# A change to a kernel

A Trainium2 kernel in raw Bass for eight cores. Each change is traced through the code before it is run; then its result is given, and at the end why.

## The inputs

From the reference program:

~~~python
D_MODEL = 1024
BATCH = 8
SEQ = 2048
DEPTH = 2
DEC_BATCH = 32
DEC_SEQ = 8
PAST_LEN = 8192
PAGE_SIZE = 128
N_A_LAYERS = DEPTH // 2
N_B_LAYERS = DEPTH - N_A_LAYERS
EPS = 1e-6
FFN_DIM = 2688
GLA_HEADS = 4
GLA_DK = D_MODEL // 2 // GLA_HEADS
GLA_DV = D_MODEL // GLA_HEADS
GLA_RANK = 16
GLA_TAU = 16.0
GLA_CHUNK = 64
GLA_QK = GLA_HEADS * GLA_DK
GLA_V = GLA_HEADS * GLA_DV
GLA_IN = 2 * GLA_QK + GLA_V + GLA_RANK + GLA_V
HEAD_DIM = 64
N_KV_HEADS = 4
HEADS_PER_GROUP = 4
DIL_GROUPS = ((128, 1), (512, 4), (2048, 16))
N_GROUPS = len(DIL_GROUPS)
N_Q_HEADS = N_GROUPS * HEADS_PER_GROUP
MAX_WINDOW = max(w for w, _ in DIL_GROUPS)
Q_BLOCK = 128
ROPE_THETA = 10000.0
kernel_name = 'yoco_gla_dilated_window_decoder_step'
def setup_inputs(seed: int = 0) -> dict:
    key = jax.random.key(seed)
    ks = jax.random.split(key, 19)
    def nrm(k, shape, scale):
        return jax.random.normal(k, shape, jnp.float32) * scale
    win_len = min(MAX_WINDOW, PAST_LEN)
    return {
        'x_prompt': nrm(ks[0], (BATCH, SEQ, D_MODEL), 1.0),
        'x_sample': nrm(ks[1], (DEC_BATCH, DEC_SEQ, D_MODEL), 1.0),
        'state_gla': nrm(ks[2], (N_A_LAYERS, DEC_BATCH, GLA_HEADS, GLA_DK, GLA_DV), 0.5),
        'cache_k_win': nrm(ks[3], (DEC_BATCH, win_len, N_KV_HEADS, HEAD_DIM), 1.0),
        'cache_v_win': nrm(ks[4], (DEC_BATCH, win_len, N_KV_HEADS, HEAD_DIM), 1.0),
        'norm_gains': 1.0 + nrm(ks[5], (DEPTH, 3, D_MODEL), 0.05),
        'ffn_w_in': nrm(ks[6], (DEPTH, 2, D_MODEL, 2 * FFN_DIM), D_MODEL ** -0.5),
        'ffn_w_out': nrm(ks[7], (DEPTH, 2, FFN_DIM, D_MODEL), FFN_DIM ** -0.5),
        'gla_w_in': nrm(ks[8], (N_A_LAYERS, D_MODEL, GLA_IN), D_MODEL ** -0.5),
        'gla_w_gate2': nrm(ks[9], (N_A_LAYERS, GLA_RANK, GLA_QK), GLA_RANK ** -0.5),
        'gla_b_gate': 2.0 + nrm(ks[10], (N_A_LAYERS, GLA_QK), 0.5),
        'gla_out_norm': 1.0 + nrm(ks[11], (N_A_LAYERS, GLA_DV), 0.05),
        'gla_w_out': nrm(ks[12], (N_A_LAYERS, GLA_V, D_MODEL), GLA_V ** -0.5),
        'kv_norm': 1.0 + nrm(ks[13], (D_MODEL,), 0.05),
        'kv_w': nrm(ks[14], (D_MODEL, 2 * N_KV_HEADS * HEAD_DIM), D_MODEL ** -0.5),
        'k_norm': 1.0 + nrm(ks[15], (HEAD_DIM,), 0.05),
        'attn_w_q': nrm(ks[16], (N_B_LAYERS, D_MODEL, N_Q_HEADS * HEAD_DIM), D_MODEL ** -0.5),
        'q_norm': 1.0 + nrm(ks[17], (N_B_LAYERS, HEAD_DIM), 0.05),
        'attn_w_out': nrm(ks[18], (N_B_LAYERS, N_Q_HEADS * HEAD_DIM, D_MODEL), (N_Q_HEADS * HEAD_DIM) ** -0.5),
    }
~~~

## The kernel

This version passes the check below. Parts that the changes do not touch are left out, as marked.

~~~python
import numpy as np
import concourse.bass as bass
import concourse.mybir as mybir
from concourse.bass_utils import run_bass_kernel_spmd
F32 = mybir.dt.float32
BF16 = mybir.dt.bfloat16
AF = mybir.ActivationFunctionType
ALU = mybir.AluOpType
AX = mybir.AxisListType
PE, ACT, DVE, PL, SP = ENGS = ("pe", "act", "dve", "pool", "sp")
EPS = 1e-6
QSC = float(128 ** -0.5)
NF = 21
NV0 = 10
# ... lines 15 to 20 stand in the diff
B_ONE, B_ID, B_BD, B_RM, B_M2, B_MG2, B_MS, B_SMK, B_MN, B_SC, B_END = 0, 128, 256, 384, 512, 1024, 1152, 1184, 1208, 1304, 1816
A_SQ, A_G, A_SCS, A_END = 0, 4, 68, 196
GCOL = {"f0": 0, "gla": 8, "f1": 16, "kv": 48, "f2": 24, "q": 32, "f3": 40}
FORM = ("f0", "f1", "f2", "f3")
NORM = {"f0": 0, "gla": 1, "f1": 2, "kv": 3, "f2": 3, "q": 4, "f3": 5}
AFTER = (1, 3, 4, 6)
def every(start, n, step=1):
    return slice(start, start + (n - 1) * step + 1, step)
def width(t):
    return 32 if t == SMP else 512
def c_act(n):
    return 0.19 + n * 0.00084
def c_dve(n, rate=1):
    return 0.16 + n / (960.0 * rate)
def c_mm(count, n):
    return count * max(n / 2400.0 + 0.0026, 0.0265)
class Plan:
    DMA_BW = 315e3
    DMA_LAT = 3.2
# ... lines 40 to 43 left out
    def __init__(self):
        self.order = {e: [] for e in ENGS}
        self.value = {}
        self.count = {}
        self.end = {}
        self.on = {}
# ... lines 50 to 54 left out
    def ready(self, eng, after, idle=True):
        t = self.free[eng] if idle else 0.0
        for a in after:
            if a in self.end and not (eng == PE and self.on[a] == PE):
                t = max(t, self.end[a])
        return t
    def place(self, step):
        eng, name, cost, after, nbytes, shape, sem = step
        t0 = self.ready(eng, after)
# ... lines 64 to 68 left out
        if nbytes:
            self.dma_free = max(self.dma_free, t0 + cost) + nbytes / self.DMA_BW
            end = self.dma_free + self.DMA_LAT
        else:
            end = t0 + cost + (0.25 if eng == PE else 0.12)
        self.order[eng].append(name)
        self.count[sem] = self.count.get(sem, 0) + (16 if nbytes else 1)
        self.value[name] = (sem, self.count[sem])
        self.end[name] = end
        self.on[name] = eng
    def spawn(self, gen, rank, base=None):
        self.seq += 1
        self.live.append([rank, self.seq, gen, None, None, base or (lambda: 0), None])
    def urgency(self, th):
        eng, _, _, after, _, shape, _ = th[3]
        rank = th[0] + th[5]()
        if eng == PE and shape != FULL:
            if shape == self.shape:
                rank -= 50
            elif sum(t[3] is not None and t[3][5] == shape and self.ready(PE, t[3][3]) <= self.free[PE] for t in self.live) < 2 \
                    and self.free[PE] < self.ready(PE, after):
                rank += 100
        if eng in (ACT, DVE):
            return (self.ready(eng, after, False) + self.FAVOUR * rank, th[1])
        return (-1e9 + rank, th[1])
    def begin(self, th):
        eng, _, _, after, _, _, _ = th[3]
        t = self.ready(eng, after)
        if eng == PE and th[5]() == -20:
            for a in after:
                if a[0] == "w":
                    t = max(t, self.end[a] + self.ROOM)
        return t
    def run(self):
        while self.live:
            self.live.sort(key=lambda h: (h[0] + h[5](), h[1]))
            moved = False
            for th in list(self.live):
                while th[3] is None:
                    if th[4] is not None:
# ... lines 109 to 121 left out
                    else:
                        eng, name, cost, after, nbytes, shape, sem, own = item
                        if own and th[6] is not None:
                            after = after + [th[6]]
                        th[3] = (eng, name, cost, after, nbytes, shape, sem)
            cands = [(self.begin(th), th) for th in self.live if th[3] is not None]
# ... lines 128 to 136 left out
def do(eng, name, cost, after=(), nbytes=0, shape=FULL, sem=None, own=True):
    return (eng, name, cost, list(after), nbytes, shape, sem or SEM_OF[name[0]], own)
def need(cond):
    return ("need", cond)
class Stock:
# ... lines 142 to 144 left out
        self.at, self.before = {}, {}
    def time(self, i):
        return max([self.plan.end[a] for a in self.by[i]], default=0.0)
    def get(self, user, n=1, cls=None, limit=99):
        def take():
# ... lines 150 to 152 left out
            for _ in range(n):
                i = min(self.idle, key=lambda i: (self.time(i), i))
                self.idle.remove(i)
                got.append(i)
            self.held[cls] = self.held.get(cls, 0) + n
            self.at[user] = got
            self.before[user] = [a for i in got for a in self.by[i]]
            return True
        yield need(take)
        return self.at[user]
    def put(self, i, by, cls=None):
        self.by[i] = tuple(by)
        self.idle.append(i)
        self.held[cls] -= 1
class Unit:
    def __init__(self, src, n, users, uid):
        self.src, self.n, self.left, self.uid = src, n, users, uid
# ... lines 170 to 175 stand in the diff
for sem_, kinds_ in {
    "pe_norm": "ns nb n0", "pe_ffn_in": "fa fg fu f4", "pe_ffn_out": "fo", "pe_gate": "lr ga", "pe_gla_v": "gv", "pe_gla_qk": "gq kt",
    "pe_rec": "ra rk ro", "pe_gla_r": "gr e3", "pe_gla_o": "go", "pe_kv": "kk kvv", "pe_rope": "p4 p5", "pe_q": "qq",
    "pe_scores": "as xs", "pe_pv": "ap xp", "pe_oproj": "op", "pe_smp": "h6 so ss",
    "act_sq": "sq", "act_rs": "r1 r2", "act_ffn": "s1 s2 s3 h1 h2 h3", "act_gate": "gl g1 g2 g3 g4", "act_copy": "vca kca",
    "act_rec": "sb rc uf", "act_r": "z1 z2 z3 e1 e4 e5", "act_rope": "p1 p2 p6 p8 pb vf", "act_exp": "ax xe", "act_on": "ao xo", "act_n": "n1 n2",
    "act_smp": "sc sx wm",
    "dve_sq": "sqd sa", "dve_h": "ha", "dve_ffn": "m1 m2 h4 h5 h7", "dve_x": "ev", "dve_gate": "gs gd q1 q2", "dve_copy": "vcd kcd dk",
    "dve_rec": "rm ru", "dve_r": "z4 z5 z6 e2", "dve_rope": "p3 p7 p9 pa vg", "dve_mask": "am xm", "dve_z": "az xz", "dve_q": "nq",
    "dve_smp": "sk su", "dve_once": "one neg zv qs", "pool_once": "zk zu zs zd", "pool_z": "zz",
}.items():
    for kind_ in kinds_.split():
        SEM_OF[kind_] = sem_
class Memory:
    def __init__(self, nc):
        def din(name, shape):
            return nc.dram_tensor(name, list(shape), F32, kind="ExternalInput").ap()
        def dout(name, shape):
            return nc.dram_tensor(name, list(shape), F32, kind="ExternalOutput").ap()
# ... lines 195 to 197 left out
        self.st_in = din("st", [16, 128, 256])
        self.ck = din("ck", [4, 128, 3328])
        self.cv = din("cv", [4, 128, 3328])
        self.wfi = din("wfi", [4 * NF, 128, 2048])
        self.wfo = din("wfo", [32, 128, 2688])
        self.wgl = din("wgl", [16, 128, 2048])
        self.wlr = din("wlr", [128, 256])
        self.gg2 = din("gg2", [128, 512])
        self.wkv = din("wkv", [2, 128, 2048])
        self.wqd = din("wqd", [3, 128, 2048])
        self.wod = din("wod", [4, 128, 1536])
        self.cbd = din("cbd", [128, B_END])
        self.cfd = din("cfd", [128, A_END])
        self.rpd = din("rpd", [4, 2, 128, 512])
        self.rsd = din("rsd", [128, 64])
        self.y_p = dout("y_p", [4, 128, 4096])
        self.y_s = dout("y_s", [128, 256])
        self.stp_o = dout("stp", [4, 128, 256])
        self.sts_o = dout("sts", [16, 128, 256])
        self.kp_o = dout("kp", [2, 128, 2048])
# ... lines 218 to 223 stand in the diff
        self.SM = A("SM", [128, 8], F32)
        self.WLR = A("WLR", [128, 8, 32], BF16)
        self.WG2 = A("WG2", [128, 512], BF16)
        self.U = A("U", [128, 4, 256], F32)
        self.Sbf = A("Sbf", [128, 4, 256], BF16)
        self.KT = A("KT", [128, 2, 2048], BF16)
        self.Vg0 = A("Vg0", [128, NV0, 256], BF16)
        self.Vg1 = A("Vg1", [128, 3, 4, 256], BF16)
        self.Vg2 = A("Vg2", [128, 16, 256], BF16)
        PST = nc.alloc_psum_tensor("pst", [128, 8, 512], F32)
        self.PS = [PST[:, b, :] for b in range(8)]
        xb = [A("x%d" % i, [128, 8, 512], F32) for i in range(2)]
        hb = [A("h%d" % i, [128, 8, 512], BF16) for i in range(2)]
        rb = [A("r%d" % i, [128, 11264], BF16) for i in range(2)]
        pb = A("pb", [128, NPB, 512], F32)
# ... lines 239 to 256 left out
        self.prod = [r[:, 0:NF * width(t)].rearrange("p (j n) -> p j n", j=NF) for t, r in enumerate(self.R)]
        self.cell = [r[:, 0:8192].rearrange("p (h c w) -> p h c w", h=4, c=4) for r in self.R[:4]]
        self.of = [r[:, 0:8192].bitcast(F32).rearrange("p (h c f w) -> p h c f w", h=4, c=4, f=2) for r in self.R[:4]]
# ... lines 260 to 264 left out
        self.Z = [r[:, 9216:11264].bitcast(F32).rearrange("p (c n) -> p c n", c=2) for r in self.R[:4]] \
            + [rsb[:, 768:896].bitcast(F32).rearrange("p (c n) -> p c n", c=2)]
        self.P = [[hb[t % 2][:, 2 * k:2 * k + 2, :].rearrange("p a n -> p (a n)") for k in range(4)] for t in range(4)]
        KA, KB = self.KT[:, 0, 512:2048], self.KT[:, 1, 512:2048]
        self.s_qT = KB[:, 0:128].rearrange("p (h n) -> p h n", h=4)
        self.s_kT = KB[:, 128:256].rearrange("p (h n) -> p h n", h=4)
        self.s_kd = KB[:, 256:384].rearrange("p (h n) -> p h n", h=4)
        self.s_vv = KA[:, 0:1024]
        self.s_ktok = KA[0:32, 1024:1536].rearrange("p (h w) -> p h w", h=4)
        self.s_kms = KB[:, 384:896].rearrange("p (h w) -> p h w", h=4)
        self.s_am = KB[:, 896:1024].rearrange("p (h w) -> p h w", h=4)
        self.s_glr = KB[:, 1024:1056]
        self.s_oT = rsb[:, 0:512].bitcast(F32).rearrange("p (m n) -> p m n", m=8)
        self.s_uT = rsb[:, 512:768].rearrange("p (m n) -> p m n", m=8)
        self.s_vf = rsb[0:32, 0:512].bitcast(F32)
        self.s_q = rsb[:, 0:384].rearrange("p (c h n) -> p c h n", c=6, h=2)
# ... lines 281 to 291 stand in the diff
                add("fi%d" % f, j, M.wfi[f * NF + j], 2048)
            for m in range(8):
                add("fo%d" % f, m, M.wfo[f * 8 + m], 2688)
                if (t, f) == (3, 3) and m % 2 == 0:
                    order[0].append(order[1].pop())
        ffn(0)
        for gi, kind in enumerate(("v", "qk", "r", "o")):
            for i in range(4):
                add(kind, i, M.wgl[gi * 4 + i], 2048)
            if t == 0 and kind == "qk":
                for s in range(4):
                    add("S0", s, M.st_in[s * 4:(s + 1) * 4].rearrange("h p d -> p h d"), 2048, 1)
                    add("S0b", s, None, 1024, 1)
        ffn(1)
        for i in range(2):
            add("kv", i, M.wkv[i], 2048)
        ffn(2)
        for i in range(3):
            add("wq", i, M.wqd[i], 2048)
        if t == 0:
            for s in range(4):
                add("ck", s, M.ck[s], 3328, 1)
                add("cv", s, M.cv[s], 3328, 1)
        for i in range(4):
            add("wo", i, M.wod[i], 1536)
        ffn(3)
    return units, order
def sq_of(t, n, m):
    return ("sqd" if (t, n) == (0, 0) and m % 2 else "sq", t, n, m)
def prod_of(t, f, j):
    return ("h7", f, j // 4 * 4) if t == SMP and f and j < NF - 1 else ("m2", t, f, j)
def gate_of(t, f, j):
    if t == SMP:
        return ("fu", t, f, j), ("fu", t, f, j)
    return (("fa", t, f, 7), ("fa", t, f, 7)) if j == 0 else (("fg", t, f, j), ("fu", t, f, j))
class Work(Plan):
# ... lines 328 to 333 stand in the diff
        self.flips = 0
        self.engine_of = {}
        self.stored = [0] * 4
    def did(self, *name):
        return name in self.end
    def rank(self, t):
        if t == SMP:
            return lambda: -20
        if t % 2:
            return lambda: 10
        return lambda: 0 if self.prog[0] - self.prog[1] <= 2048 * LEADS[t // 2][self.stage[t]] else 20
    def stock(self, t):
        return self.spool if t == SMP else self.pool
    def either(self):
        self.flips ^= 1
        return ACT if self.flips else DVE
    def use(self, t, kind, i):
        u = self.units[(0 if t == SMP else t, kind, i)]
        yield need(lambda: u.ready)
        if t != SMP:
            self.prog[t % 2] += u.n
        return u
    def leave(self, u, *names):
        u.ends.extend(names)
        u.left -= 1
    def weights(self, ring):
        live, off = [], 0
        yield need(lambda: self.did("x", 0, 3))
        for k, u in enumerate(self.lists[ring]):
            if off + u.n > RING or u.uid[1] == "ck":
                off = 0
# ... lines 365 to 371 stand in the diff
            u.over = [o for _, _, o in over]
            t, kind, i = u.uid
            u.gates = []
            if kind == "fi0" and t == 0 and i < 2:
                u.gates = [("x", 0, (1, 3)[i])]
            elif kind == "fi0" and t == 1 and i < 4:
                ahead = self.units[(0, "fi0", (14, 16, 18, 20)[i])]
                yield need(lambda: ahead.ready)
# ... lines 380 to 392 stand in the diff
            after = []
            if prev is not None:
                after = [("y", prev, m) for m in (2 * q, 2 * q + 1)]
                yield need(lambda: all(a in self.end for a in after))
            if t == SMP:
                yield need(lambda: self.did("c0"))
            if t == 1:
                u = self.units[(0, "fi0", (5, 7, 9, 11)[q])]
                yield need(lambda: u.ready)
                after = [u.name]
            yield do(ACT if t == 0 and q % 2 else SP, ("x", t, q), 0.1, after, width(t) * 1024, sem="x%s_%d" % ("s" if t == SMP else t % 2, q))
        if t == 0:
            self.spawn(self.squares(t, range(0, 8, 2)), -1, self.rank(t))
            self.spawn(self.squares(t, range(1, 8, 2)), -1, self.rank(t))
        else:
            if t == SMP:
# ... lines 409 to 414 left out
    def square(self, t, n, m):
        w = width(t)
        src = ("x", t, 0 if t == SMP else m // 2) if n == 0 else ("ev", t, n, m)
        sq = sq_of(t, n, m)
        yield do(DVE if sq[0] == "sqd" else ACT, sq, c_dve(w) if sq[0] == "sqd" else c_act(w), [src], own=False)
# ... lines 420 to 427 left out
    def factor(self, t, n):
        w = width(t)
        if (t, n) == (0, 0):
# ... lines 431 to 433 left out
            for m in range(8):
                yield need(lambda: sq_of(0, 0, m) in self.end)
# ... lines 436 to 450 left out
    def apply(self, t, s, free=True):
# ... lines 452 to 459 left out
        self.spawn(go(), -2, self.rank(t))
# ... lines 461 to 463 left out
    def ffn(self, t, f):
        n, s = width(t), FORM[f]
        pool = self.stock(t)
        def post(j):
            g, up = gate_of(t, f, j)
            yield from pool.get(("ffn", t, f, j), 1, (t % 2, "ffn"), 4)
            key = ("fi", t, f, j)
# ... lines 471 to 494 left out
        if four:
            for j in range(0, NF - 1, 4):
                us = []
                for z in range(4):
                    us.append((yield from self.use(t, "fi%d" % f, j + z)))
# ... lines 500 to 504 left out
                self.spawn(post4(j), -3, self.rank(t))
        for j in ([NF - 1] if four else range(NF)):
            u = yield from self.use(t, "fi%d" % f, j)
            key = ("fi", t, f, j)
# ... lines 509 to 520 left out
            self.spawn(post(j), -3, self.rank(t))
        yield need(lambda: all(prod_of(t, f, j) in self.end for j in range(14)))
        for m in range(8):
            u = yield from self.use(t, "fo%d" % f, m)
            key = ("fo", t, f, m)
            yield from self.banks.get(key)
            for q in range(3):
                js = range(7 * q, 7 * q + 7)
                yield need(lambda: all(prod_of(t, f, j) in self.end for j in js))
                yield do(PE, ("fo", t, f, m, q), c_mm(7, n), [prod_of(t, f, j) for j in js] + [u.name] + self.banks.before[key])
            self.leave(u, ("fo", t, f, m, 2))
            self.spawn(self.add_fo(t, f, m), -4, self.rank(t))
    def add_fo(self, t, f, m):
        n = AFTER[f]
        yield do(DVE, ("ev", t, n, m), c_dve(width(t)), [("fo", t, f, m, 2)])
        self.banks.put(self.banks.at[("fo", t, f, m)][0], [("ev", t, n, m)])
        if n == 6:
            yield do(SP, ("y", t, m), 0.1, [], width(t) * 512, sem="y%s_%d" % ("s" if t == SMP else t % 2, m))
# ... lines 539 to 544 left out
    def lowrank(self, t):
        yield from self.banks.get(("lr", t))
        for q in range(2):
            yield need(lambda: all(self.did("ha", t, "gla", kt) for kt in range(4 * q, 4 * q + 4)))
            yield do(PE, ("lr", t, q), 0.02 + c_mm(1, width(t)), [("ha", t, "gla", 4 * q + 3)] + self.banks.before[("lr", t)], shape=QCOLS)
    def gla(self, t):
# ... lines 551 to 568 left out
        self.spawn(gate(), -5, self.rank(t))
# ... lines 570 to 574 left out
        for hp in range(2):
# ... lines 576 to 579 left out
            for c in range(4):
# ... lines 581 to 583 left out
                self.spawn(vpost(hp, c, self.either()), -3, self.rank(t))
# ... lines 585 to 602 left out
        for hd in range(4):
            u = yield from self.use(t, "qk", hd)
# ... lines 605 to 609 left out
            self.spawn(qkpost(hd), -4, self.rank(t))
            if hd % 2:
                self.spawn(self.recur(t, hd // 2), -5, self.rank(t))
# ... lines 613 to 639 left out
        self.spawn(squares_out(), -5, self.rank(t))
        for hd in range(4):
            u = yield from self.use(t, "r", hd)
            for f in range(2):
# ... lines 644 to 646 left out
                self.spawn(rpost(hd, f), -4, self.rank(t))
            self.leave(u, ("gr", t, hd, 1))
        yield need(lambda: all(self.did("z6", t, m // 2, m % 2) for m in range(8)))
        for q in range(4):
            u = yield from self.use(t, "o", q)
            for z in range(2):
# ... lines 653 to 655 left out
                self.spawn(self.add_lin(t, 2, 2 * q + z, key), -4, self.rank(t))
            self.leave(u, ("go", t, q, 1))
    def recur(self, t, hp):
# ... lines 659 to 661 left out
        yield need(lambda: all(("k", t, hd) in self.engine_of and self.engine_of["k", t, hd] in self.end for hd in hs))
        for c in range(4):
            yield need(lambda: ("v", t, hp, c) in self.engine_of and self.engine_of["v", t, hp, c] in self.end)
# ... lines 665 to 677 left out
        if t == 3:
            yield do(ACT, ("uf", hp), 2 * c_act(256))
            yield do(SP, ("st", hp), 0.1, [], 262144, sem="stp%d" % hp)
    def gla_s(self):
# ... lines 682 to 708 left out
        for hd in range(4):
            u = yield from self.use(t, "qk", hd)
# ... lines 711 to 727 left out
        for s in range(4):
# ... lines 729 to 740 left out
            yield do(SP, ("sd", s), 0.1, [], 524288, sem="sts%d" % s)
            self.leave(us, ("sd", s), ("sc", s))
# ... lines 743 to 764 left out
        for q in range(4):
            u = yield from self.use(t, "o", q)
            for z in range(2):
# ... lines 768 to 770 left out
                self.spawn(self.add_lin(t, 2, 2 * q + z, key), -4, self.rank(t))
            self.leave(u, ("go", t, q, 1))
    def tables(self, t, which):
# ... lines 774 to 776 left out
        for z in range(2):
            yield do(SP, ("tb", t, which, z), 0.1, self.pool.before[("tab", t, which)], 262144, sem="tab%d%d" % (t % 2, z))
    def rotate(self, t, w, bank, b, limit, write):
# ... lines 780 to 785 left out
        yield do(DVE, ("p3", t, w), c_dve(n), [("tb", t, which, 0)])
# ... lines 787 to 792 left out
        yield do(DVE, ("p7", t, w), c_dve(n), [("p5", t, w), ("tb", t, which, 1)])
# ... lines 794 to 800 left out
        pool.put(a, [("pb", t, w), ("ko", t, w)] if w < 2 else [("pa", t, w)], (t % 2, "rope"))
# ... lines 802 to 807 left out
    def kv(self, t):
        n, bk = width(t), self.banks
        left = [2]
        def kpost(w):
            def write():
# ... lines 813 to 815 left out
                yield do(SP, ("ko", t, w), 0.1, [], n * 512, sem="ko%s%d" % ("s" if t == SMP else t % 2, w))
            yield from self.rotate(t, w, ("kk", t, 7), bk.at[("kk", t)][w], 3, write)
            left[0] -= 1
            if left[0] == 0:
                self.give_tables(t, 0, (0, 1))
        u = yield from self.use(t, "kv", 0)
        yield from bk.get(("kk", t), 2)
        for kt in range(8):
            yield need(lambda: self.did("ha", t, "kv", kt))
            yield do(PE, ("kk", t, kt), c_mm(2, n), [("ha", t, "kv", kt), u.name] + bk.before[("kk", t)])
        for w in range(2):
            self.spawn(kpost(w), -4, self.rank(t))
        self.leave(u, ("kk", t, 7))
        u = yield from self.use(t, "kv", 1)
        for bp in range(1 if t == SMP else 2):
            yield from bk.get(("kvv", t, bp))
            yield do(PE, ("kvv", t, bp), c_mm(8 if t == SMP else 16, 256), [u.name] + bk.before[("kvv", t, bp)])
            self.spawn(self.vpost(t, bp), -4, self.rank(t))
        self.leave(u, ("kvv", t, bp))
    def vpost(self, t, bp):
        bk, n = self.banks, width(t)
        if t == SMP:
# ... lines 838 to 840 left out
            yield do(SP, ("vo", t, bp), 0.1, [("vf", t, bp)], 32768, sem="vs", own=False)
# ... lines 842 to 846 left out
        yield do(SP, ("vo", t, bp), 0.1, [("vf", t, bp)], 262144, sem="vo%d%d" % (t % 2, bp), own=False)
        self.pool.put(self.pool.at[("vf", t, bp)][0], [("vo", t, bp)], (t % 2, "vf"))
        self.stored[t] += 1
        if self.stored[t] == 2:
            yield do(PL, ("v1", t), 1.0, [("vo", t, 0), ("vo", t, 1)], 524288, sem="vg1%d" % (t % 2))
            yield do(PL, ("v2", t), 1.0, [("vo", t, 0), ("vo", t, 1)], 524288, sem="vg2%d" % (t % 2))
    def queries(self, t):
        n, bk = width(t), self.banks
        left = [6]
        def qpost(w):
# ... lines 857 to 860 left out
            left[0] -= 1
            if left[0] == 0:
                self.give_tables(t, 1, range(2, 8))
        if t == SMP:
            yield do(DVE, ("qs",), 0.2, [("fo", t, 2, 7, 2)])
        for q in range(3):
            u = yield from self.use(t, "wq", q)
# ... lines 868 to 871 left out
            for z in range(2):
                self.spawn(qpost(2 + 2 * q + z), -4, self.rank(t))
            self.leave(u, ("qq", t, q, 7))
    def attention(self, t):
        bk = self.banks
        yield do(PL, ("zz", t), 2.0, [("fo", t, 2, 7, 2)])
        left = [12]
        def worker(slot):
            for i in range(slot, 12, 4):
# ... lines 881 to 897 left out
                left[0] -= 1
        yield need(lambda: self.did("v2", t) and self.did("pb", t, 0) and self.did("pb", t, 1))
        for s in range(4):
            self.spawn(worker(s), -5 + 0.1 * s, self.rank(t))
        yield need(lambda: left[0] == 0)
# ... lines 903 to 910 left out
    def project(self, t):
        n, bk = width(t), self.banks
        for q in range(4):
            u = yield from self.use(t, "wo", q)
            for z in range(2):
# ... lines 916 to 918 left out
                self.spawn(self.add_lin(t, 5, 2 * q + z, key), -4, self.rank(t))
            self.leave(u, ("op", t, q, 1))
    def attention_s(self):
        t, bk = SMP, self.banks
        for s in range(4):
            uk, uv = (yield from self.use(t, "ck", s)), (yield from self.use(t, "cv", s))
            if s == 0:
                yield need(lambda: all(self.did("pa", t, w) for w in range(8)) and self.did("pb", t, 0) and self.did("pb", t, 1))
# ... lines 927 to 939 left out
    def tile(self, t):
        yield from self.load_x(t)
        yield need(lambda: self.did("c0"))
        yield from self.norm(t, "f0")
        yield from self.ffn(t, 0)
        yield need(lambda: self.did("c4"))
# ... lines 946 to 954 left out
        self.apply(t, "kv", False)
        yield from self.kv(t)
# ... lines 957 to 968 left out
    def prologue(self):
        def landed(j):
            u = self.units[(0, "fi0", j)]
            return need(lambda: u.ready)
        yield do(DVE, ("one",), 0.2)
        yield do(ACT, ("wm",), 1.5)
        yield need(lambda: self.did("x", 0, 3))
        yield do(SP, ("c0",), 0.1, [], A_END * 512, sem="c0")
        yield do(PL, ("zk",), 2.4)
        yield do(PL, ("zu",), 2.0)
        yield do(PL, ("zs",), 1.0)
        yield do(PL, ("zd",), 0.2)
        yield landed(16)
        yield do(PL, ("c1",), 1.0, [], (B_END - B_ID) * 512, sem="c1")
        yield landed(18)
        yield do(PL, ("c2",), 1.0, [], 262144, sem="c2")
        yield do(PL, ("c3",), 1.0, [], 131072, sem="c3")
        yield do(SP, ("c4",), 0.1, [], 32768, sem="c4")
        yield do(DVE, ("neg",), 0.1)
        yield do(DVE, ("zv",), 0.4)
# ... lines 989 to 994 stand in the diff
        self.run()
        return self
class Waits:
    def __init__(self, e):
        self.e, self.seen = e, {}
    def wait_ge(self, sem, value):
        if self.seen.get(sem.name, 0) < value:
            self.seen[sem.name] = value
            self.e.wait_ge(sem, value)
def counters(nc, W):
    sems = {s: nc.alloc_semaphore(s) for s in W.count}
    dmas = {W.value[n][0] for n in W.order[SP] + [n for e in ENGS for n in W.order[e] if n[0] in ("x", "w", "v1", "v2", "c1", "c2", "c3")]}
    def D(*name):
        s, v = W.value[name]
        return sems[s], v
    def I(*name):
        s, _ = W.value[name]
        return sems[s], 16 if s in dmas else 1
    return sems, D, I
def tensor_program(e, M, W, D, I):
    w = Waits(e)
    PS, bank, before = M.PS, W.banks.at, W.banks.before
# ... lines 1017 to 1019 left out
    def unit(t, kind, i):
        u = W.units[(0 if t == SMP else t, kind, i)]
# ... lines 1022 to 1024 left out
    def mm(out, pairs, start=True, stop=True):
        last = len(pairs) - 1
        for i, (l, r) in enumerate(pairs):
            ins = e.matmul(out, lhsT=l, rhs=r, start=(start and i == 0), stop=(stop and i == last))
        return ins
    def nb(k):
        if k == 0:
            w.wait_ge(*D("one"))
        for _ in range((72, 12, 46)[k]):
# ... lines 1034 to 1047 left out
    def halves(t, f, j):
        bs = bank["fi", t, f, j]
        return (PS[bs[0]], PS[bs[1]]) if t != SMP else (PS[bs[0]][:, 0:32], PS[bs[0]][:, 32:64])
    def fa(t, f, kt):
        v = unit(t, "fi%d" % f, 0).rearrange("p (kt c) -> p kt c", kt=8)
        if kt == 0:
            free(("fi", t, f, 0))
        w.wait_ge(*D("ha", t, FORM[f], kt))
        for z, out in enumerate(halves(t, f, 0)):
            ins = mm(out, [(v[:, kt, z * 128:(z + 1) * 128], M.h[t][:, kt, :])], kt == 0, kt == 7)
        ins.then_inc(*I("fa", t, f, kt))
    def fg(t, f, j, z=0):
        v = unit(t, "fi%d" % f, j).rearrange("p (kt c) -> p kt c", kt=8)
        if z == 0:
            free(("fi", t, f, j))
# ... lines 1063 to 1066 left out
    def f4(f, j):
        vs = [unit(SMP, "fi%d" % f, j + z).rearrange("p (kt c) -> p kt c", kt=8) for z in range(4)]
# ... lines 1069 to 1081 left out
    def fo(t, f, m, q):
        v = unit(t, "fo%d" % f, m).rearrange("p (kt c) -> p kt c", kt=NF)
        if q == 0:
            free(("fo", t, f, m))
# ... lines 1086 to 1088 left out
        mm(PS[bank["fo", t, f, m][0]][:, 0:width(t)], [(v[:, j, :], M.prod[t][:, j, :]) for j in js], q == 0, q == 2).then_inc(*I("fo", t, f, m, q))
# ... lines 1090 to 1121 left out
    def gq(t, hd, z):
        v = unit(t, "qk", hd).rearrange("p (kt c) -> p kt c", kt=8)
# ... lines 1124 to 1165 left out
    def ro(t, hp, c):
# ... lines 1167 to 1170 left out
        elif t:
# ... lines 1172 to 1236 left out
    def kk(t, kt):
        v = unit(t, "kv", 0).rearrange("p (kt c) -> p kt c", kt=8)
        if kt == 0:
            free(("kk", t))
        w.wait_ge(*D("ha", t, "kv", kt))
        for z, b in enumerate(bank["kk", t]):
            ins = mm(PS[b][:, 0:width(t)], [(v[:, kt, z * 128:(z + 1) * 128], M.h[t][:, kt, :])], kt == 0, kt == 7)
        ins.then_inc(*I("kk", t, kt))
    def kvv(t, bp):
        v = unit(t, "kv", 1).rearrange("p (kt c) -> p kt c", kt=8)
# ... lines 1247 to 1269 left out
    def qq(t, q, kt):
        v = unit(t, "wq", q).rearrange("p (kt c) -> p kt c", kt=8)
# ... lines 1272 to 1274 left out
        for z, b in enumerate(bank["qq", t, q]):
# ... lines 1276 to 1285 left out
    def scores(t, i):
# ... lines 1287 to 1293 left out
        if g < 2:
            for bi, (k0, st, _) in enumerate(key_blocks(t, i)):
                for jj in range(2):
                    for hp in range(2):
                        ins = e.matmul(PS[bs[hp]][:, bi * 256 + jj * 128:bi * 256 + jj * 128 + 128],
                                       lhsT=M.KT[hp * 64:hp * 64 + 64, jj, every(k0, 128, st)],
# ... lines 1300 to 1310 left out
    def pv(t, i):
# ... lines 1312 to 1318 left out
        elif g == 1:
# ... lines 1320 to 1322 left out
        if g < 2:
# ... lines 1324 to 1326 left out
            for bi, (_, _, V) in enumerate(kbs):
# ... lines 1328 to 1370 left out
    def xp(s):
# ... lines 1372 to 1380 left out
        first = True
        for (blk, g, qs) in M.s_blocks:
            for jj in range(2):
                e.matmul(ov[:, :, jj, g, qs], lhsT=V3[:, blk, jj * 128:(jj + 1) * 128], rhs=P4[:, :, jj, g, qs],
                         start=first, stop=False, skip_group_check=True)
                first = False
# ... lines 1387 to 1391 left out
    def op(t, q, z):
        v = unit(t, "wo", q).rearrange("p (kt c) -> p kt c", kt=6)
# ... lines 1394 to 1397 left out
    kinds = {"nb": nb, "n0": n0, "ns": ns, "fa": fa, "fg": fg, "fu": fu, "f4": f4, "h6": h6, "fo": fo, "lr": lr, "ga": ga, "gv": gv, "gq": gq,
             "kt": kt, "ra": ra, "rk": rk, "ro": ro, "so": so, "ss": ss, "e3": e3, "gr": gr, "go": go, "kk": kk, "kvv": kvv, "p4": p4, "p5": p5,
             "qq": qq, "as": scores, "ap": pv, "xs": xs, "xp": xp, "op": op}
    for name in W.order[PE]:
        kinds[name[0]](*name[1:])
def scalar_program(e, M, W, D, I):
# ... lines 1404 to 1434 left out
    def s1(t, f, j):
        vacant(t, ("ffn", t, f, j))
        w.wait_ge(*D(*gate_of(t, f, j)[0]))
        act(buf(t, ("ffn", t, f, j)), PS[bank["fi", t, f, j][0]][:, 0:width(t)], AF.Exp, -1.0).then_inc(*I("s1", t, f, j))
# ... lines 1439 to 1458 left out
    def gl(t):
        w.wait_ge(*D("lr", t, 1))
        if t == SMP:
            w.wait_ge(*D("zk"))
            e.copy(out=M.s_glr, in_=PS[bank["lr", t][0]][:, 0:32]).then_inc(*I("gl", t))
        else:
            vacant(t, ("glr", t))
            e.copy(out=buf(t, ("glr", t))[:, 0:256].bitcast(BF16), in_=PS[bank["lr", t][0]]).then_inc(*I("gl", t))
# ... lines 1467 to 1490 left out
    def vca(t, hp, c):
        w.wait_ge(*D("gv", t, hp, c, 1))
        p = PS[bank["gv", t, hp, c][0]]
        if t == SMP:
            w.wait_ge(*D("zk"))
            ins = e.copy(out=M.s_vv[0:32, hp * 512:(hp + 1) * 512], in_=p[0:32, :])
        else:
            ins = e.copy(out=M.cell[t][:, 2 * hp:2 * hp + 2, c, 256:512], in_=p.rearrange("p (a w) -> p a w", a=2))
        ins.then_inc(*I("vca", t, hp, c))
    def kca(t, hd):
        w.wait_ge(*D("kt", t, hd))
        e.copy(out=M.ktok[t][:, hd, :, :], in_=PS[bank["kt", t, hd][0]].bitcast(BF16)[:, 0:512].rearrange("p (c w) -> p c w", c=4)).then_inc(*I("kca", t, hd))
# ... lines 1503 to 1508 left out
        ins.then_inc(*I("sb", t, hp, c))
    def rc(t, hp, c):
        w.wait_ge(*D("ro", t, hp, c))
        e.copy(out=M.of[t][:, 2 * hp:2 * hp + 2, c, :, :].rearrange("p a f w -> p a (f w)"),
               in_=PS[bank["ro", t, hp, c][0]].rearrange("p (a w) -> p a w", a=2)).then_inc(*I("rc", t, hp, c))
    def uf(hp):
        w.wait_ge(*D("ru", 3, hp, 3))
        for hd in (2 * hp, 2 * hp + 1):
            ins = e.mul(M.U[:, hd, :], M.U[:, hd, :], M.dec[3][:, hd, 3:4])
        ins.then_inc(*I("uf", hp))
    def sc(s):
        us, ub = W.units[(0, "S0", s)], W.units[(0, "S0b", s)]
        w.wait_ge(*D(*us.name))
        for o in ub.over:
            if o.name:
                w.wait_ge(*D(*o.name))
            for name in o.ends:
                w.wait_ge(*D(*name))
        e.copy(out=ub.ap.rearrange("p (h w) -> p h w", h=4), in_=us.ap.bitcast(F32).rearrange("p (h w) -> p h w", h=4)).then_inc(*I("sc", s))
    def sx(s):
        w.wait_ge(*D("so", s))
        e.copy(out=M.s_oT[:, :, s * 8:s * 8 + 8], in_=PS[bank["so", s][0]][:, 0:64].rearrange("p (m n) -> p m n", m=8)).then_inc(*I("sx", s))
    s_sq = M.spb[:, 8:10, :].rearrange("p a n -> p (a n)").bitcast(BF16)
    def e1(t, k):
        if t == SMP:
            for s in range(4):
                w.wait_ge(*D("sx", s))
            if k:
                w.wait_ge(*D("e3", t, 0))
            act(s_sq.rearrange("p (h n) -> p h n", h=4), M.s_oT[:, k::2, :], AF.Square, 1.0 / 16).then_inc(*I("e1", t, k))
        else:
            vacant(t, ("sqo", t, k))
            w.wait_ge(*D("rc", t, k // 2, 3))
            act(buf(t, ("sqo", t, k)).bitcast(BF16), M.of[t][:, k].rearrange("p c f w -> p (c f w)"), AF.Square, 1.0 / 16).then_inc(*I("e1", t, k))
    def e4(t, hd=None):
        if t == SMP:
# ... lines 1545 to 1589 left out
    def p2(t, r):
        n = width(t)
        w.wait_ge(*D("c0"))
# ... lines 1593 to 1601 left out
    def pb(t, r):
# ... lines 1603 to 1610 left out
        e.copy(out=dst, in_=buf(t, ("rope", t, r), 1)).then_inc(*I("pb", t, r))
    def vf(t, bp):
        w.wait_ge(*D("kvv", t, bp))
        if t == SMP:
            ins = e.copy(out=M.s_vf, in_=PS[bank["kvv", t, bp][0]][0:32, 0:256])
        else:
            vacant(t, ("vf", t, bp))
            ins = e.copy(out=buf(t, ("vf", t, bp)), in_=PS[bank["kvv", t, bp][0]])
# ... lines 1619 to 1631 left out
    def ao(t, i):
        w.wait_ge(*D("ap", t, i))
        p = PS[bank["ap", t, i][0]]
        if i < 8:
            cols = every(128 * i, 128) if i < 4 else every(i - 4, 128, 4)
            g = i // 4
            ins = e.copy(out=M.On[t][:, 2 * g:2 * g + 2, cols], in_=p[:, 0:256].rearrange("p (a w) -> p a w", a=2))
        else:
            o = p[:, 0:256].rearrange("p (a r w) -> p a r w", a=2, r=4)
            for jj in range(2):
                ins = e.copy(out=M.On[t][:, 4 + jj, :].rearrange("p (i r) -> p r i", r=16)[:, 4 * (i - 8):4 * (i - 8) + 4, :], in_=o[:, jj])
# ... lines 1643 to 1657 left out
    def xo(s):
# ... lines 1659 to 1661 left out
        for hp in range(2):
            rows = slice(64 * hp, 64 * hp + 64)
            ins = e.copy(out=On[rows, :, :, 8 * s:8 * s + 8], in_=ov[rows, hp])
        ins.then_inc(*I("xo", s))
    kinds = {"wm": wm, "x": x, "sq": sq, "r1": r1, "r2": r2, "s1": s1, "s2": s2, "s3": s3, "h1": h1, "h2": h2, "h3": h3, "gl": gl, "g1": g1, "g2": g2,
             "g3": g3, "g4": g4, "vca": vca, "kca": kca, "sb": sb, "rc": rc, "uf": uf, "sc": sc, "sx": sx, "e1": e1, "e4": e4, "e5": e5, "z1": z1,
             "z2": z2, "z3": z3, "p1": p1, "p2": p2, "p6": p6, "p8": p8, "pb": pb, "vf": vf, "ax": ax, "ao": ao, "n1": n1, "n2": n2, "xe": xe, "xo": xo}
    for name in W.order[ACT]:
        kinds[name[0]](*name[1:])
def vector_program(e, M, W, D, I):
# ... lines 1672 to 1684 left out
    def neg():
        w.wait_ge(*D("c0"))
# ... lines 1687 to 1699 left out
    def ha(t, s, m):
        w.wait_ge(*D("c0"))
# ... lines 1702 to 1706 left out
    def m1(t, f, j):
        w.wait_ge(*D("s3", t, f, j))
        b = buf(t, ("ffn", t, f, j))
        tt(b, b, PS[bank["fi", t, f, j][0]][:, 0:width(t)], ALU.mult).then_inc(*I("m1", t, f, j))
    def m2(t, f, j):
        w.wait_ge(*D("m1", t, f, j))
        w.wait_ge(*D(*gate_of(t, f, j)[1]))
        up = PS[bank["fi", t, f, j][0]][:, 32:64] if t == SMP else PS[bank["fi", t, f, j][1]]
# ... lines 1715 to 1722 left out
    def h7(f, j):
        w.wait_ge(*D("h6", f, j))
        if f == 2:
            w.wait_ge(*D("vo", SMP, 0))
        e.tensor_copy(out=M.prod[SMP][:, j:j + 4, :].rearrange("p a n -> p (a n)"), in_=PS[bank["h6", f, j][0]].bitcast(BF16)[:, 0:128]).then_inc(*I("h7", f, j))
    def ev(t, n, m):
        n_ = width(t)
        if n in AFTER:
            f = AFTER.index(n)
            w.wait_ge(*D("fo", t, f, m, 2))
            ins = stt(M.x[t][:, m, :], PS[bank["fo", t, f, m][0]][:, 0:n_], 0.5, M.x[t][:, m, :], ALU.mult, ALU.add)
# ... lines 1734 to 1740 left out
    def gs(t, hd):
        w.wait_ge(*D("g2", t, hd))
        if t == SMP:
            w.wait_ge(*D("c0"))
# ... lines 1745 to 1809 left out
    def ru(t, hp, c):
# ... lines 1811 to 1815 left out
        elif t:
# ... lines 1817 to 1830 left out
    def su(s, hp):
        w.wait_ge(*D("ss", s, hp))
        w.wait_ge(*D("sc", s))
        S0 = W.units[(0, "S0", s)].ap.bitcast(F32).rearrange("p (h w) -> p h w", h=4)
# ... lines 1835 to 1870 left out
    def table(t, r, z):
        if t == SMP:
            w.wait_ge(*D("c4"))
            return M.stabs[:, z * 32:(z + 1) * 32]
        w.wait_ge(*D("tb", t, int(r > 1), z))
        return M.pb[W.pool.at["tab", t, int(r > 1)][z]]
    def p3(t, r):
        w.wait_ge(*D("c0"))
# ... lines 1879 to 1968 left out
    def qs():
        w.wait_ge(*D("fo", SMP, 2, 7, 2))
        e.memset(M.R[SMP][:, 0:384], 0.0).then_inc(*I("qs"))
    kinds = {"one": one, "neg": neg, "zv": zv, "qs": qs, "sqd": sqd, "sa": sa, "ha": ha, "m1": m1, "m2": m2, "h4": h4, "h5": h5, "h7": h7, "ev": ev, "gs": gs, "gd": gd,
             "q1": q1, "q2": q2, "dk": dk, "vcd": vcd, "kcd": kcd, "rm": rm, "ru": ru, "sk": sk, "su": su, "e2": e2, "z4": z4, "z5": z5, "z6": z6,
             "p3": p3, "p7": p7, "p9": p9, "pa": pa, "vg": vg, "am": am, "az": az, "nq": nq, "xm": xm, "xz": xz}
    for name in W.order[DVE]:
        kinds[name[0]](*name[1:])
def gpsimd_program(e, M, W, D, I):
    w = Waits(e)
    def weights(ring, k):
        u = [u for u in W.lists[ring] if u.name == ("w", ring, k)][0]
        for name in u.gates:
            w.wait_ge(*D(*name))
        for o in u.over:
            if o.name:
# ... lines 1985 to 1990 stand in the diff
        e.memset(M.KT[:, :, 512:2048], 0.0).then_inc(*I("zk"))
    def zu():
        e.memset(M.U[:], 0.0).then_inc(*I("zu"))
    def zs():
        e.memset(M.Sbf[:], 0.0).then_inc(*I("zs"))
    def zd():
        e.memset(M.dec[1][:], 1.0).then_inc(*I("zd"))
    def c1():
        e.dma_start(out=M.CB[:, B_ID:], in_=M.cbd[:, B_ID:]).then_inc(*I("c1"))
    def c2():
        e.dma_start(out=M.WG2[:], in_=M.gg2[:, :]).then_inc(*I("c2"))
    def c3():
        e.dma_start(out=M.WLR[:].rearrange("p a b -> p (a b)"), in_=M.wlr[:, :]).then_inc(*I("c3"))
    def zz(t):
        w.wait_ge(*D("fo", t, 2, 7, 2))
        e.memset(M.Z[t], 0.0).then_inc(*I("zz", t))
    def v1(t):
        for bp in range(2):
            w.wait_ge(*D("vo", t, bp))
        e.dma_start(out=M.Vg1[:, t % 3].rearrange("p r w -> p (r w)"),
                    in_=M.vp_o[t * 512:(t + 1) * 512, :].rearrange("(p r) w -> p (r w)", r=4)).then_inc(*I("v1", t))
    def v2(t):
        for bp in range(2):
            w.wait_ge(*D("vo", t, bp))
        e.dma_start(out=M.Vg2[32 * t:32 * t + 32].rearrange("p r w -> p (r w)"),
                    in_=M.vp_o[t * 512:(t + 1) * 512, :].rearrange("(p r) w -> p (r w)", r=16)).then_inc(*I("v2", t))
    kinds = {"w": weights, "zk": zk, "zu": zu, "zs": zs, "zd": zd, "c1": c1, "c2": c2, "c3": c3, "zz": zz, "v1": v1, "v2": v2}
    for name in W.order[PL]:
        kinds[name[0]](*name[1:])
def sync_program(e, M, W, D, I, sems):
    w = Waits(e)
    def x(t, q):
# ... lines 2023 to 2025 left out
        if t == 1:
            w.wait_ge(*D(*W.units[(0, "fi0", (5, 7, 9, 11)[q])].name))
        elif t > 1:
# ... lines 2029 to 2031 left out
    def c0():
        e.dma_start(out=M.CF[:], in_=M.cfd[:, :]).then_inc(*I("c0"))
    def c4():
        e.dma_start(out=M.stabs[:], in_=M.rsd[:, :]).then_inc(*I("c4"))
    def tb(t, which, z):
# ... lines 2037 to 2039 left out
        e.dma_start(out=M.pb[k], in_=M.rpd[t, z]).then_inc(*I("tb", t, which, z))
    def ko(t, r):
        w.wait_ge(*D("pa", t, r))
        src = M.sp1[W.spool.at["rope", t, r][1]] if t == SMP else M.pb[W.pool.at["rope", t, r][1]]
        dst = M.ks_o[r] if t == SMP else M.kp_o[r][:, t * 512:(t + 1) * 512]
        e.dma_start(out=dst, in_=src).then_inc(*I("ko", t, r))
    def vo(t, bp):
        w.wait_ge(*D("vf", t, bp))
        if t == SMP:
            e.dma_start(out=M.vs_o[:, :], in_=M.s_vf).then_inc(*I("vo", t, bp))
        else:
            B = 4 * t + 2 * bp
            e.dma_start(out=M.vp_o[B * 128:(B + 2) * 128, :].rearrange("(a p) w -> p a w", p=128),
                        in_=M.pb[W.pool.at["vf", t, bp][0]].rearrange("p (a w) -> p a w", a=2)).then_inc(*I("vo", t, bp))
    def st(hp):
        w.wait_ge(*D("uf", hp))
        e.dma_start(out=M.stp_o[2 * hp:2 * hp + 2].rearrange("h p d -> p h d"), in_=M.U[:, 2 * hp:2 * hp + 2, :]).then_inc(*I("st", hp))
    def sd(s):
        for hp in range(2):
            w.wait_ge(*D("su", s, hp))
        S0 = W.units[(0, "S0", s)].ap.bitcast(F32).rearrange("p (h w) -> p h w", h=4)
        e.dma_start(out=M.sts_o[s * 4:(s + 1) * 4].rearrange("h p d -> p h d"), in_=S0).then_inc(*I("sd", s))
    def y(t, m):
        w.wait_ge(*D("ev", t, 6, m))
# ... lines 2064 to 2070 stand in the diff
            for s in ends:
                if not s.startswith("y1"):
                    w.wait_ge(sems[s], W.count[s])
        kinds[name[0]](*name[1:])
    for s in ends:
        w.wait_ge(sems[s], W.count[s])
def build():
    nc = bass.Bass("TRN2", target_bir_lowering=False)
    M = Memory(nc)
    units, order = weight_units(M)
    W = Work(units, order).make()
    for u in units.values():
        u.ap = M.rings[u.ring][:, u.lo:u.hi]
    sems, D, I = counters(nc, W)
    with nc.Block() as block:
        block.tensor(lambda e: tensor_program(e, M, W, D, I))
# ... lines 2087 to 2091 left out
def build_consts():
# ... lines 2093 to 2115 left out
    for s in range(4):
        for g, dil in enumerate((1, 4, 16)):
# ... lines 2118 to 2135 left out
def make_in_maps(inp, ncores=8):
# ... lines 2137 to 2145 left out
    win = f(inp["ffn_w_in"]).reshape(4, 8, 128, 2, NF, 128)
    wfi = win.transpose(0, 4, 2, 1, 3, 5).reshape(4 * NF, 128, 2048)
    wfo = f(inp["ffn_w_out"]).reshape(4, NF, 128, 8, 128).transpose(0, 3, 2, 1, 4).reshape(32, 128, NF * 128)
# ... lines 2149 to 2165 left out
    kvw, wq, wo = f(inp["kv_w"]), f(inp["attn_w_q"])[0], f(inp["attn_w_out"])[0]
    shared = {
        "wfi": f(wfi), "wfo": f(wfo), "wgl": f(wgl), "wlr": f(glw.reshape(128, 256)), "gg2": f(gw2.reshape(128, 512)),
        "wkv": f(np.stack([cols(kvw[:, i * 256:(i + 1) * 256], 8).reshape(128, 2048) for i in range(2)])),
        "wqd": f(np.stack([cols(wq[:, i * 256:(i + 1) * 256], 8).reshape(128, 2048) for i in range(3)])),
        "wod": f(np.stack([cols(wo[:, i * 256:(i + 1) * 256], 6).reshape(128, 1536) for i in range(4)])),
# ... lines 2172 to 2178 left out
    for i in range(ncores):
# ... lines 2180 to 2182 left out
        m["st"] = f(inp["state_gla"][0, 4 * i:4 * i + 4]).reshape(16, 128, 256)
# ... lines 2184 to 2198 left out
    return tuple(np.ascontiguousarray(a.astype(np.float32)) for a in (y_p, y_s, stp, sts, kp, vp, ks, vs))
# ... lines 2200 to 2206 left out
~~~

## The check

Each version is built for the chip and then run in the instruction-level simulator with its race detector on. The run must end, and the outputs must be finite and agree with the reference within bounds. A version can fail by a data race, a semaphore race, a deadlock, NaN or inf, wrong values, a read of memory that it has not written, or a refusal by the build. The simulator fills memory that was never written with NaN and refuses most reads of bytes that still belong to an earlier tile.

## Change 1, to the kernel above

~~~diff
--- before.py
+++ after.py
@@ -15,6 +15,7 @@
 NPB = 11
 RING = 12288
 NWS = 8
+RAMP = 60
 LEADS = ((24,) * 7, (24,) * 7)
 FULL, ROWS, COLS, QCOLS = range(4)
 SMP = 4
@@ -170,6 +171,9 @@
         self.ready = False
         self.ap = None
         self.name = None
+        self.copy = None
+        self.keep = None
+        self.first = None
         self.ends = []
         self.over = []
 SEM_OF = {}
@@ -218,6 +222,9 @@
         self.vp_o = dout("vp", [2048, 256])
         self.ks_o = dout("ks", [2, 128, 32])
         self.vs_o = dout("vs", [32, 256])
+        self.bf = {kind: [nc.dram_tensor("bf_%s%d" % (kind, i), [128, n], BF16).ap() for i in range(count)]
+                   for kind, count, n in [("fi%d" % f, NF, 2048) for f in range(4)] + [("fo%d" % f, 8, 2688) for f in range(4)]
+                   + [(kind, 4, 2048) for kind in ("v", "qk", "r", "o")] + [("kv", 2, 2048), ("wq", 3, 2048), ("wo", 4, 1536)]}
         self.rings = [A("ring%d" % i, [128, RING], BF16) for i in range(2)]
         self.CB = A("CB", [128, B_END], BF16)
         self.CF = A("CF", [128, A_END], F32)
@@ -281,11 +288,18 @@
         self.s_P = rsb[:, 1024:1120]
         self.s_P2 = rsb[:, 1120:1216]
         self.s_blocks = [(0, 0, slice(0, 8))] + [(1 + r, 1, slice(r, 8, 4)) for r in range(4)] + [(5 + r, 2, slice(r, r + 1)) for r in range(8)]
+def keeps(k):
+    return k >= RAMP or k * k // (2 * RAMP) < (k + 1) ** 2 // (2 * RAMP)
 def weight_units(M):
     units, order = {}, [[], []]
     for t in range(4):
         def add(kind, i, src, n, users=0, t=t):
             u = units[(t, kind, i)] = Unit(src, n, users or (1 if t else 2), (t, kind, i))
+            if kind in M.bf:
+                if t == 0:
+                    u.keep = M.bf[kind][i] if keeps(len(order[0])) else None
+                elif units[(0, kind, i)].keep is not None:
+                    u.src, u.first = M.bf[kind][i], units[(0, kind, i)]
             order[t % 2].append(u)
         def ffn(f, t=t):
             for j in range(NF):
@@ -328,6 +342,8 @@
     def __init__(self, units, order):
         super().__init__()
         self.units, self.lists = units, order
+        for u in units.values():
+            u.copy = ("wc",) + u.uid[1:] if u.keep is not None else None
         self.banks, self.pool, self.spool = Stock(self, 8), Stock(self, NPB), Stock(self, 10)
         self.prog = [0, 0]
         self.stage = [0] * 5
@@ -365,7 +381,7 @@
             lo, hi = off, off + u.n
             off = hi
             over = [(a, b, o) for (a, b, o) in live if a < hi and b > lo]
-            yield need(lambda: all(o.left == 0 for _, _, o in over))
+            yield need(lambda: all(o.left == 0 and (o.copy is None or o.copy in self.end) for _, _, o in over))
             live = [x for x in live if x not in over] + [(lo, hi, u)] + [(a, lo, o) for a, b, o in over if a < lo] \
                 + [(hi, b, o) for a, b, o in over if b > hi]
             u.ring, u.lo, u.hi = ring, lo, hi
@@ -380,13 +396,19 @@
                 u.gates = [ahead.name]
             elif kind == "fi0" and t > 1 and 1 <= i <= 5:
                 u.gates = [("x", t, 3)]
+            if u.first is not None:
+                u.gates = u.gates + [u.first.copy]
             yield need(lambda: all(a in self.end for a in u.gates))
             if u.src is None:
                 u.ready = True
                 continue
             u.name = ("w", ring, k)
-            yield do(PL, u.name, 1.0, u.gates + [a for o in u.over for a in o.ends], u.n * 512, sem="w%d_%d" % (ring, k % NWS))
+            yield do(PL, u.name, 1.0, u.gates + [a for o in u.over for a in o.ends + ([o.copy] if o.copy else [])], u.n * (256 if u.first else 512), sem="w%d_%d" % (ring, k % NWS))
             u.ready = True
+    def copies(self):
+        for k, u in enumerate(u for u in self.lists[0] if u.keep is not None):
+            yield need(lambda: u.ready)
+            yield do(SP, u.copy, 0.1, [u.name], u.n * 256, sem="wc%d" % (k % NWS))
     def load_x(self, t):
         prev = t - 2 if t in (2, 3) else None
         for q in range(1 if t == SMP else 4):
@@ -989,6 +1011,7 @@
     def make(self):
         self.spawn(self.weights(0), -30)
         self.spawn(self.weights(1), -29)
+        self.spawn(self.copies(), -28)
         self.spawn(self.prologue(), -25)
         for t in (0, SMP, 1, 2, 3):
             self.spawn(self.tile(t), 0, self.rank(t))
@@ -1985,6 +2008,8 @@
                 w.wait_ge(*D(*o.name))
             for name in o.ends:
                 w.wait_ge(*D(*name))
+            if o.copy:
+                w.wait_ge(*D(*o.copy))
         dst = u.ap.bitcast(F32).rearrange("p (h d) -> p h d", h=4) if u.uid[1] == "S0" else u.ap
         e.dma_start(out=dst, in_=u.src).then_inc(*I("w", ring, k))
     def zk():
@@ -2064,7 +2089,11 @@
         n = width(t)
         dst = M.y_s if t == SMP else M.y_p[t]
         e.dma_start(out=dst[:, m * n:(m + 1) * n], in_=M.x[t][:, m, :]).then_inc(*I("y", t, m))
-    kinds = {"x": x, "c0": c0, "c4": c4, "tb": tb, "ko": ko, "vo": vo, "st": st, "sd": sd, "y": y}
+    def wc(kind, i):
+        u = W.units[(0, kind, i)]
+        w.wait_ge(*D(*u.name))
+        e.dma_start(out=u.keep, in_=u.ap).then_inc(*I("wc", kind, i))
+    kinds = {"wc": wc, "x": x, "c0": c0, "c4": c4, "tb": tb, "ko": ko, "vo": vo, "st": st, "sd": sd, "y": y}
     ends = [s for s in W.count if s.startswith(("y0", "y1", "ys", "ko", "vo", "vs", "stp", "sts"))]
     for name in W.order[SP]:
         if name == ("y", 3, 0):
~~~

### Trace

**Step 1. Hunks in order.**
- `RAMP = 60` is a new constant.
- `Unit` gains `copy`, `keep`, `first`.
- `self.bf` adds BF16 DRAM tensors, one per weight unit kind and index.
- `keeps(k)` selects which tile-0 units are saved. Tiles 1 to 3 take `src` from the saved tensor.
- `u.copy` names the save `("wc", kind, i)`.
- `weights`: the plan-time `need` includes `o.copy`; gates include `u.first.copy`; the load's `after` list includes `o.copy`.
- `copies()`: SP DMAs on semaphores `wc0..wc7`.
- `make` spawns it.
- Pool's `weights` waits on `o.copy`.
- SP gains `wc`.

**Step 2. Are the new operands legal?** `e.dma_start(out=u.keep, in_=u.ap)` moves BF16 ring bytes `[128, n]` to a BF16 DRAM tensor of `[128, n]`. There is no cast, so SP may issue it; the Trainium skill's DMA page reserves casts for GpSimd. A kept reload is BF16 to BF16 on Pool. Names such as `bf_fi011` are unique, because the FFN index is one digit. Legal.

**Step 3. Is `bf` read before it is written?** A later tile has `u.gates + [u.first.copy]`, and Pool runs `for name in u.gates: w.wait_ge(*D(*name))` before `dma_start`. `D` gives the copy's semaphore and value. Since `W.order[SP]` feeds `dmas`, the increment is 16. A reload follows its save; this closes at the gate loop.

**Step 4. Can two copies in flight share a `wc` semaphore?** Copies k and k+8 share one. SP issues copy k+8 after `w.wait_ge(*D(*u.name))` for its own unit. Pool loads in ring order, so the question is whether some load at or before that unit overlapped unit k and waited for its copy.

With 2048-element units a lap holds six. Early on the kept units are sparse, which makes the distance larger. The awkward place is ck/cv, where each `ck` resets `off` to 0 and only 0 to 6656 is reused. Running the offsets gives wq0 5376-7424, wq1 7424-9472, wq2 9472-11520. After cv3, wo0 is 6656-8192 and wo1 is 8192-9728. wo1 overlaps wq2, so Pool waits for wq2's copy at wo1, two kept units later. The copy eight later (fi3 unit 3) is issued after that. The shared semaphore is ordered.

**Step 5. Who overwrites ring bytes that a copy still reads?** Pool loads wait through `if o.copy: w.wait_ge(*D(*o.copy))`. One kind of unit is not written by Pool: `add("S0b", s, None, 1024, 1)` has `src` None, and `weights` does `u.ready = True; continue`. Its bytes are written by ACT in `sc(s)`: `e.copy(out=ub.ap..., in_=us.ap...)`. The waits there are `us.name`, then for each `o in ub.over` only `o.name` and `o.ends`. There is no wait on `o.copy`, and the diff does not touch `sc`. The question is whether any S0b lies over a kept unit.

**Step 6. Offsets in ring 0.** fi0 units 0 to 17 make three laps. Units 18 to 20 take 0-6144. fo0 (indices 21 to 28) lies at 6144-8832, 8832-11520, 0-2688, 2688-5376, 5376-8064, 8064-10752, 0-2688, 2688-5376. Then:
- v0 (29) 5376-7424, v1 (30) 7424-9472, v2 (31) 9472-11520.
- v3 (32) wraps to 0-2048.
- qk0 (33) 2048-4096, qk1 4096-6144, qk2 6144-8192, qk3 (36) 8192-10240.
- S0_0 (37) 10240-12288, which fits exactly.
- S0b_0 (38) wraps to 0-1024, over v3.
- S0_1 1024-3072, S0b_1 3072-4096, S0_2 4096-6144, S0b_2 6144-7168, S0_3 7168-9216, S0b_3 9216-10240.

**Step 7. Which of these are kept?** `keeps(32)`: 1024//120 = 8 and 1089//120 = 9, so v3 is kept. `keeps(33)`: 9 and 1156//120 = 9, not kept. `keeps(34)`: 9 and 10, kept. `keeps(35)`: 10 and 10, not kept. `keeps(36)`: 10 and 1369//120 = 11, kept.

- S0b_1 lies over qk0 and S0b_2 over qk2, neither kept.
- S0b_3 lies over qk3, kept. S0_3 also overlaps qk3, so Pool waited for that copy before loading S0_3, and `sc(3)` waits for S0_3. Ordered.
- S0b_0 lies over v3, kept. S0_0 overlaps v2 and the remnant of fi0 unit 17 at 11520-12288. `keeps(31)` is 8 against 8, and `keeps(17)` is 2 against 2, so neither has a copy.

**Step 8. Does anything else order v3's copy before `sc(0)`?** The copy's completion raises `wc0` (v3 is kept ordinal 8, second use). It is waited for by Pool at S0_1, index 39, and by the t=1 reload of v3. Loads 33 to 37 on Pool wait only for copies of units up to v1. `sc(0)` waits for S0_0, v3's landing and v3's matmuls; all of these can finish while SP's DMA still reads 0-1024. The planner's `o.copy in self.end` shows only that the copy was placed in the plan; it emits no hardware wait. SP issue order says nothing of completion either.

One indirect path could exist: Pool waits at S0_1, then makes a later ring-1 load, whose consumer ACT waits on before `sc(0)`. That depends on the plan's ACT order, and lines 729 to 740, which place `sc`, are left out. Nothing printed establishes such a chain. The suspicion stands: SP's DMA read of v3 and ACT's write of S0b_0 to the same 1024 columns have no ordering wait.

**Step 9. Remaining places.** Could the new Pool waits deadlock against SP? The plan issues a load only after its copy is in `self.end`, and SP's `wc` waits only for an already placed load. Queue orders come from one simulated schedule, so no cycle appears. `ends` omits `wc`, but every kept copy is waited for by a t=1 gate.

**Step 10. Weighing.** Legality, DRAM ordering and semaphore sharing close. The one open fault is `sc(0)`, which overwrites v3's ring bytes without `wc` for v3. The expected first failure is a data race in the ring; if an incidental chain through Pool and ring 1 orders it, the version passes.

Verdict before the run: it fails with a data race (chance of passing: 27 in 100).

### Result

The version failed with a data race.

~~~text
RaceCondition: Single-core race (core 0)
WRITE(ring0) without proper synchronization with prior op READ(ring0) that updates wc0 to 32, but this WRITE only waited on wc0 >= 16. The prior op is SDMA packets on HWDGE queue of SP (qSPDynamicHW) engines 0,1,2,3,4,5,6,7,8,9,10,11,12,13,14,15 (#17 on engine 0).
Prior Instruction I-27213 :  SP DMACopy out=[dt.bfloat16@bf_v3_set:[[2048, 128], [1, 2048]]] in=[dt.bfloat16@ring0_set:[[12288, 128], [1, 2048]]] queue=qSPDynamicHW mode=Copy oob_is_err=True cce_op=AluOpType.bypass single_packet=False ant_dge_precooked=True  update:S[wc0]+=16
Current Instruction I-16493 : ACT TensorCopy out=[dt.bfloat16@ring0_set:[[12288, 128], [1, 1024]]] in=[dt.float32@ring0_set+5120:[[6144, 128], [1, 1024]]]  update:S[act_smp]++1
~~~

## Trying a fix

Step 8 found it. The prior read is SP's copy of v3 into `bf_v3`, counted at `wc0` 32; the ACT write at column 0, 1024 wide, is `sc(0)` on S0b_0. The cure is a wait on `o.copy` in `sc`, the only ring overwrite outside Pool's loads.

~~~diff
--- before.py
+++ after.py
@@ -1548,4 +1548,6 @@
             for name in o.ends:
                 w.wait_ge(*D(*name))
+            if o.copy:
+                w.wait_ge(*D(*o.copy))
         e.copy(out=ub.ap.rearrange("p (h w) -> p h w", h=4), in_=us.ap.bitcast(F32).rearrange("p (h w) -> p h w", h=4)).then_inc(*I("sc", s))
     def sx(s):
~~~

ACT now waits for `wc0` at 32 before it writes columns 0 to 1024. The next `wc0` increment comes from a copy whose load follows Pool's own wait at S0_1, so the count is sound. The planner readies S0b_0 only after placing v3's copy, so a deadlock is unlikely. The left-out lines that place `sc` and a race hidden behind this one are the remaining risks. Chance of passing: 85 in 100.

The patched version passed the check.

The run confirms that the race is gone, and no second fault showed; the patched version was not run on a chip. The patch cures the fault and gives up only an overlap: `sc(0)` cannot write until v3's save has landed. "the only ring overwrite outside Pool's loads" is too wide: `sd` stores S0 after `su`, so `su` likely rewrites S0's ring bytes, behind Pool's wait. No other printed place needs mending.

## Why change 1 failed

The deciding rule is the one on the Trainium skill's DMA page: only the full completion count shows that a DMA is done with its bytes. The `after` lists and `need` order the plan and emit no wait. Before the change, `sc` was protected by `o.name` and `o.ends`, which covered every reader of the weights under an `S0b`.

On a chip `bf_v3` could receive S0b data, and later tiles would reload it; not run.

The trace in hindsight. Steps 5 to 8 decided it: the S0b writer without a load, S0b_0 over v3, v3 kept, and no wait on its copy. Their recount holds, as do the closings for qk3 through S0_3 and for wq2 at wo1.

Step 8 left open an indirect chain through Pool and ring 1, resting on left-out lines 729 to 740. The failing run settles that: no chain reached the second count of `wc0`. The patched version bears out, in the simulator, the closings on `bf` ordering, shared `wc` semaphores and deadlock.

To carry over. To carry over, for this kernel's kind of case: when a change adds an asynchronous DMA reader of a reused buffer on SP's queue, list every writer of those bytes, including compute instructions on other engines, and check that each writer off that queue is ordered behind the DMA's completion by an emitted wait, either its own or one further up its chain of waits, as with qk3 through S0_3; an entry in the planner's dependency list is not that wait.
